# A change to a kernel

A Trainium2 kernel in Tile for eight cores. Each change is traced through the code before it is run; then its result is given, and at the end why.

## The inputs

From the reference program:

~~~python
D_MODEL = 1024
BATCH = 1
SEQ = 512
DEPTH = 2
N_A_LAYERS = DEPTH // 2
N_B_LAYERS = DEPTH - N_A_LAYERS
SSM_EXPAND = 2
D_INNER = SSM_EXPAND * D_MODEL
SSM_HEAD_DIM = 64
SSM_HEADS = D_INNER // SSM_HEAD_DIM
SSM_GROUPS = 4
SSM_HEADS_PER_GROUP = SSM_HEADS // SSM_GROUPS
SSM_STATE = 128
SSM_CONV = 4
SSM_CHUNK = 128
SSM_CONV_DIM = D_INNER + 2 * SSM_GROUPS * SSM_STATE
SSM_IN_DIM = D_INNER + SSM_CONV_DIM + SSM_HEADS
ATT_HEAD_DIM = 64
ATT_HEADS = D_MODEL // (2 * ATT_HEAD_DIM)
ATT_V_DIM = 2 * ATT_HEAD_DIM
ATT_BLOCK = 128
K_DIM = ATT_HEADS * 2 * ATT_HEAD_DIM
V_TOTAL = ATT_HEADS * ATT_V_DIM
NUM_BUCKETS = 32
MAX_DISTANCE = 128
FFN_DIM = 256 * ((8 * D_MODEL // 3 + 255) // 256)
FFN_CONV = 3
EPS = 1e-6
kernel_name = 'yoco_mamba2_diffattn_convffn'
~~~

The reference program's inputs, by name, type and shape, before any split over the cores:

~~~text
x: bfloat16 [1, 512, 1024]
ssm_ln_g: bfloat16 [1, 1024]
ssm_in_w: bfloat16 [1, 1024, 5152]
ssm_conv_w: bfloat16 [1, 4, 3072]
ssm_conv_b: bfloat16 [1, 3072]
ssm_dt_bias: bfloat16 [1, 32]
ssm_a_log: bfloat16 [1, 32]
ssm_d: bfloat16 [1, 32]
ssm_norm_g: bfloat16 [1, 2048]
ssm_out_w: bfloat16 [1, 2048, 1024]
kv_ln_g: bfloat16 [1024]
kv_w: bfloat16 [1024, 2048]
k_norm_g: bfloat16 [64]
rel_bias: bfloat16 [32, 8]
attn_ln_g: bfloat16 [1, 1024]
q_w: bfloat16 [1, 1024, 1024]
q_norm_g: bfloat16 [1, 64]
lam_vecs: bfloat16 [1, 4, 64]
subln_g: bfloat16 [1, 128]
attn_out_w: bfloat16 [1, 1024, 1024]
ffn_ln_g: bfloat16 [2, 1024]
ffn_up_w: bfloat16 [2, 1024, 5632]
ffn_conv_w: bfloat16 [2, 3, 5632]
ffn_conv_b: bfloat16 [2, 5632]
ffn_down_w: bfloat16 [2, 2816, 1024]
~~~

## The kernel

This version passes the check below.

~~~python
import math
import numpy as np
import concourse.bass as bass
import concourse.tile as tile
from concourse import mybir
BF = mybir.dt.bfloat16
H = mybir.dt.float16
F32 = mybir.dt.float32
I32 = mybir.dt.int32
A = mybir.ActivationFunctionType
M = mybir.AluOpType
X = mybir.AxisListType.X
C8 = ("core_a", "core_b", "hbm")
GROUPS = [list(range(8))]
EPS = 1e-6
LAM_INIT = 0.8 - 0.6 * math.exp(-0.3)
MAGIC = float(0x5F3759DF)
NEG = -30000.0
NCH = 2
TC = 512 // NCH
TS = TC // 8
NB = TC // 128
FT = [(0, 128), (128, 128), (256, 96)]
def input_shard_spec():
    return {
        "ssm_out_w": (None, C8, None),
        "ssm_norm_g": (None, C8),
        "ssm_dt_bias": (None, C8),
        "ssm_a_log": (None, C8),
        "ssm_d": (None, C8),
        "rel_bias": (None, C8),
        "q_w": (None, None, C8),
        "attn_out_w": (None, C8, None),
        "ffn_down_w": (None, C8, None),
    }
def _bucket(dist):
    n = np.maximum(dist, 0)
    nf = np.maximum(n, 1).astype(np.float32)
    large = 16 + (np.log(nf / np.float32(16)) / np.float32(math.log(8.0)) * np.float32(16)).astype(np.int32)
    return np.where(n < 16, n, np.minimum(large, 31))
def _constants():
    i = np.arange(128)
    ident = np.eye(128, dtype=np.float16)
    triu = (i[:, None] <= i[None, :]).astype(np.float16)
    maskgt = (i[:, None] > i[None, :]).astype(np.float16)
    ones = np.ones((128, 128), np.float16)
    blk = (i[:, None] // 64 == i[None, :] // 64).astype(np.float16)
    c16 = np.concatenate([ident, triu, maskgt, ones, blk], axis=1)
    m = np.arange(384)
    dist = 255 - m
    oh = np.zeros((32, 384), np.float16)
    oh[_bucket(dist), m] += 1
    oh[31, :] -= 1
    oh[:, dist < 0] = 0
    rowmask = np.where(dist < 0, NEG, 0.0).astype(np.float16)
    pad = np.zeros((128, 768), np.float16)
    pad[:32, :384] = oh
    pad[:, 384:] = rowmask[None]
    return np.concatenate([c16, pad], axis=1)
def kernel(tc: tile.TileContext, ins: dict, outs: list) -> None:
    nc = tc.nc
    V, S, P, T = nc.vector, nc.scalar, nc.gpsimd, nc.tensor
    E = mybir.EngineType
    out = outs[0]
    pid = nc.sync.partition_id()
    cdram = nc.inline_tensor(_constants(), name="kconst")
    with tc.sbuf_pool(name="wt", bufs=1) as wp, tc.sbuf_pool(name="wk", bufs=2) as kp, tc.psum_pool(
        name="ps", bufs=1
    ) as pp, tc.tile_pool(name="dr", bufs=1, space=bass.MemoryType.DRAM) as dp, tc.manual_schedule(
        engines={E.PE, E.DVE, E.Activation, E.SP}
    ):
        def mm(name):
            return pp.tile([128, 512], F32, name=name, tag="mm", bufs=4)
        def sx(name, shape=(128, 512), dtype=F32):
            return pp.tile(list(shape), dtype, name=name, tag="sx", bufs=4)
        def bc(ap, shape):
            return ap.to_broadcast(shape)
        def wload(dst, src):
            nc.sync.dma_start(out=dst, in_=src.rearrange("(k p) c -> p k c", p=128))
        xt = wp.tile([NCH * TS, 1024], BF, name="xt")
        nc.sync.dma_start(
            out=xt[:], in_=ins["x"][0].rearrange("(c r t) d -> r c t d", c=NCH, r=8)[bass.ds(pid, 1)].rearrange(
                "o c t d -> (o c) t d"
            )
        )
        kc = wp.tile([128, 1408], H, name="kc")
        nc.scalar.dma_start(out=kc[:, 0:640], in_=cdram[:, 0:640])
        ident, triu, maskgt, ones, blk = (kc[:, j * 128:(j + 1) * 128] for j in range(5))
        onehot, rowmask = kc[0:32, 640:1024], kc[:, 1024:1408]
        g0t = wp.tile([8, 128], BF, name="g0t")
        nc.scalar.dma_start(out=g0t[:], in_=ins["ssm_ln_g"][0].rearrange("(k p) -> k p", p=128))
        win = wp.tile([128, 8, 772], BF, name="win")
        gpo = (pid // 2) * 128
        ssm_in = ins["ssm_in_w"][0]
        pr = wp.tile([128, 704], BF, name="pr")
        V.memset(pr[:], 0.0)
        epst = wp.tile([128, 1], F32, name="epst")
        V.memset(epst[:], EPS)
        cw, cb = ins["ssm_conv_w"][0], ins["ssm_conv_b"]
        bv = wp.tile([128, 12], BF, name="bv")
        for j, nm in enumerate(("ssm_dt_bias", "ssm_a_log", "ssm_d")):
            P.dma_start(out=bv[:, 4 * j:4 * j + 4], in_=ins[nm][0:1, :].to_broadcast([128, 4]))
        wload(win[:, :, 768:772], ssm_in[:, bass.ds(pid * 4 + 5120, 4)])
        wload(win[:, :, 512:640], ssm_in[:, bass.ds(gpo + 4096, 128)])
        for q, n, src in ((0, 4, cw), (4, 1, cb)):
            nc.sync.dma_start(
                out=pr[q:q + n, 352:608].rearrange("k (h c) -> k h c", h=2),
                in_=src[:, 2048:3072].rearrange("k (h c) -> k h c", h=2)[:, :, bass.ds(gpo, 128)],
            )
            nc.sync.dma_start(out=pr[q:q + n, 0:256], in_=src[:, bass.ds(pid * 256, 256)])
        wload(win[:, :, 640:768], ssm_in[:, bass.ds(gpo + 4608, 128)])
        wload(win[:, :, 256:512], ssm_in[:, bass.ds(pid * 256 + 2048, 256)])
        gt = wp.tile([37, 128], BF, name="gt")
        def grow(r0, n, src):
            nc.sync.dma_start(out=gt[r0:r0 + n, :], in_=src)
        gate_n = [0]
        def gate(ap):
            gate_n[0] += 1
            t = wp.tile([1, 16], H, name=f"gate{gate_n[0]}")
            nc.sync.dma_start(out=t[:], in_=ap)
        wup, wdn = [None, None], [None, None]
        def load_ffn(l):
            u = wp.tile([128, 8, 704], BF, name=f"wup{l}")
            for h in range(2):
                wload(u[:, :, 352 * h:352 * h + 352], ins["ffn_up_w"][l][:, bass.ds(pid * 352 + 2816 * h, 352)])
            d = wp.tile([128, 3, 1024], BF, name=f"wdn{l}")
            dw = ins["ffn_down_w"][l]
            nc.sync.dma_start(out=d[:, 0:2, :], in_=dw[0:256, :].rearrange("(k p) c -> p k c", p=128))
            nc.sync.dma_start(out=d[0:96, 2, :], in_=dw[256:352, :])
            wup[l] = u
            wdn[l] = d
        wout = wp.tile([128, 2, 1024], BF, name="wout")
        wqkvh = wp.tile([128, 8, 384], H, name="wqkvh")
        wouth = wp.tile([128, 2, 1024], H, name="wouth")
        wo = wp.tile([128, 1024], BF, name="wo")
        lv = wp.tile([128, 4, 64], BF, name="lv")
        rb = wp.tile([32, 1], BF, name="rb")
        idb = wp.tile([128, 128], BF, name="idb")
        V.tensor_copy(idb[:], ident)
        S.preload_act_table_set("natural_log_exp_and_others")
        spare = []
        def fill(n=1):
            for _ in range(min(n, len(spare))):
                spare.pop(0)()
        pend = []
        def flush():
            while pend:
                pend.pop(0)()
        def table(name):
            S.preload_act_table_set(name)
        LNEXP, SILU = "natural_log_exp_and_others", "silu_and_others"
        def rsqrt(v, shape, name):
            y = kp.tile(shape, F32, name=name + "y")
            a = kp.tile(shape, F32, name=name + "a")
            V.tensor_scalar(y[:].bitcast(I32), v.bitcast(I32), -0.5, MAGIC, M.mult, M.add)
            for _ in range(2):
                V.tensor_tensor(a[:], y[:], y[:], M.mult)
                V.scalar_tensor_tensor(a[:], a[:], -0.5, v, M.mult, M.mult)
                V.scalar_tensor_tensor(y[:], a[:], 1.5, y[:], M.add, M.mult)
                flush()
            return y
        def rsqrt_act(v, shape, name, dtype=F32, **kw):
            y = kp.tile(shape, F32, name=name + "l", bufs=1)
            S.activation(y[:], v, A.Ln, **kw)
            z = kp.tile(shape, dtype, name=name + "e", bufs=1)
            S.activation(z[:], y[:], A.Exp, scale=-0.5)
            return z
        g0p = sx("g0p", (128, 8), BF)
        T.transpose(g0p[:], g0t[:], idb[0:8, 0:8])
        g0 = wp.tile([128, 8], F32, name="g0")
        V.tensor_copy(g0[:], g0p[:])
        xp = sx("xp", (128, 8, NCH * TS), BF)
        for k in range(8):
            T.transpose(xp[:, k, :], xt[:, k * 128:(k + 1) * 128], idb[0:NCH * TS, 0:NCH * TS])
        xres = [wp.tile([128, 8, TS], F32, name=f"xres{c}") for c in range(NCH)]
        xalls = [None] * NCH
        xgs = [None] * NCH
        sqs = [None] * NCH
        def norm1(c, gain):
            xr = xres[c]
            sq = kp.tile([128, 8, TS], BF, name="sq")
            S.activation(sq[:], xr[:], A.Square)
            xg = xr
            if gain is not None:
                xg = kp.tile([128, 8, TS], F32, name="xg")
                V.tensor_tensor(xg[:], xr[:], bc(gain.unsqueeze(2), [128, 8, TS]), M.mult)
            sqs[c], xgs[c] = sq, xg
        def norm2(c, act=False):
            sq, xg = sqs[c], xgs[c]
            ss = sx("ss")
            for k in range(8):
                T.matmul(ss[:, :TS], ones, sq[:, k, :], start=k == 0, stop=k == 7)
            if act:
                r = rsqrt_act(ss[:, :TS], [128, TS], "nr", bias=epst[:], scale=1.0 / 1024)
            else:
                v = kp.tile([128, TS], F32, name="nv")
                V.tensor_scalar(v[:], ss[:, :TS], 1.0 / 1024, EPS, M.mult, M.add)
                r = rsqrt(v[:], [128, TS], "nr")
            xh = kp.tile([128, 8, TS], H, name="xh")
            V.tensor_tensor(xh[:], xg[:], bc(r[:].unsqueeze(1), [128, 8, TS]), M.mult)
            xall = kp.tile([128, 8, 8, TS], H, name="xall")
            with tc.collective(replica_groups=GROUPS, shared_outs=[xall[:]], sems=1, stream=c) as cc:
                inc = cc.remote_dma_broadcast_einops(
                    xall[:].rearrange("p r k t -> p r (k t)"),
                    xh[:].rearrange("p k t -> p (k t)"),
                    remote_sem=cc.sems[0],
                    repeat="R p f -> S p R f",
                )
                cc.wait_inc(cc.sems[0], inc, acquire=[xall[:]])
            xalls[c] = xall
        recs = [None] * NCH
        def exchange(c, snd, width, dtype):
            rec = kp.tile([128, 8, width], dtype, name="rec", tag="rec")
            with tc.collective(replica_groups=GROUPS, shared_outs=[rec[:]], sems=1, stream=c) as cc:
                inc = cc.remote_dma_broadcast_einops(
                    rec[:], snd[:], remote_sem=cc.sems[0], rearrange="R p S f -> S p R f"
                )
                cc.wait_inc(cc.sems[0], inc, acquire=[rec[:]])
            recs[c] = rec
        def project(snd, lhs, rhs):
            n = len(rhs)
            def part(ps, dd, ks):
                for j in range(2):
                    for k in ks:
                        T.matmul(ps[:, j * TC:(j + 1) * TC], lhs(k, 2 * dd + j), rhs[k], start=k == 0, stop=k == n - 1)
            def put(eng, ps, dd, j0, j1):
                o = snd[:, :, (2 * dd + j0) * TS:(2 * dd + j1) * TS].rearrange("p s (j t) -> p j s t", t=TS)
                i = ps[:, j0 * TC:j1 * TC].rearrange("p (j s t) -> p j s t", s=8, t=TS)
                if eng is S:
                    S.copy(o, i)
                else:
                    V.tensor_copy(o, i)
            for dd in range(3):
                ps = mm("pj")
                part(ps, dd, range(n))
                put(S, ps, dd, 0, 2)
            for j, eng in ((0, V), (1, S)):
                ps = mm("pj")
                for k in range(n):
                    T.matmul(ps[:, j * TC:(j + 1) * TC], lhs(k, 6 + j), rhs[k], start=k == 0, stop=k == n - 1)
                put(eng, ps, 3, j, j + 1)
        def reduce_add(c, rec):
            sm = sx("sm")
            for r in range(8):
                T.matmul(sm[:, :TC], ident, rec[:, r, 0:TC], start=r == 0, stop=r == 7)
            xr = xres[c][:].rearrange("p k t -> p (k t)")
            V.tensor_tensor(xr, xr, sm[:, :TC], M.add)
        def warm(n):
            ps = sx("warm")
            for _ in range(n):
                T.matmul(ps[:], ident, kc[:, 0:512], start=True, stop=True)
        for c in range(NCH):
            V.tensor_copy(xres[c][:], xp[:, :, c * TS:(c + 1) * TS])
            norm1(c, g0[:])
            norm2(c, act=True)
            warm(4 if c == 0 else 2)
        par = wp.tile([128, 6, 48], F32, name="par")
        pcols = [(0, 128), (128, 128), (256, 96), (352, 128), (480, 128), (608, 96)]
        pssm = [0, 1, 3, 4]
        def params(b, r0, r1):
            o, n = pcols[b]
            tp = sx("tp", (128, 48), BF)
            T.transpose(tp[0:n, 0:r1], pr[0:r1, o:o + n], idb[0:r1, 0:r1])
            V.tensor_copy(par[0:n, b, r0:r1], tp[0:n, r0:r1])
        dsm = wp.tile([128, 18, 128], H, name="dsm")
        bvf = wp.tile([128, 12], F32, name="bvf")
        aneg = wp.tile([128, 4], F32, name="aneg")
        dch = wp.tile([128, 2], F32, name="dch")
        def sdiag(i):
            for k in range(4):
                V.tensor_scalar(dsm[:, 4 * i + k, :], ident, par[:, pssm[i], k:k + 1], None, M.mult)
        def dskip():
            for i in range(2):
                V.tensor_scalar(dsm[:, 16 + i, :], ident, dch[:, i:i + 1], None, M.mult)
        for i in (2, 3, 0, 1):
            params(pssm[i], 0, 5)
        sdiag(2)
        V.tensor_copy(bvf[:], bv[:])
        S.activation(aneg[:], bvf[:, 4:8], A.Exp)
        for j in range(2):
            dv = bvf[64 * j:64 * j + 64, 8:12].rearrange("p (t j) -> p t j", j=2)[:, :, j]
            V.tensor_copy(dch[64 * j:64 * j + 64, :], dv)
        idf = wp.tile([4, 4], F32, name="idf")
        V.tensor_copy(idf[:], ident[0:4, 0:4])
        g = wp.tile([128, 37], F32, name="g")
        dff = wp.tile([128, 36, 128], H, name="dff")
        def gains():
            gp = sx("gp", (128, 38), BF)
            T.transpose(gp[:, 0:37], gt[:], idb[0:37, 0:37])
            V.tensor_copy(g[:], gp[:, 0:37])
        def fold_out():
            for k in range(2):
                V.tensor_scalar(wouth[:, k, :], wout[:, k, :], g[:, 32 + k:33 + k], None, M.mult)
        def fdiag(l, b, k):
            o, n = pcols[b]
            return lambda: V.tensor_scalar(
                dff[0:n, 18 * l + 3 * b + k, 0:n],
                ident[0:n, 0:n],
                par[0:n, b, 32 + 3 * l + k:33 + 3 * l + k],
                None,
                M.mult,
            )
        gate(xalls[0][0:1, 7, 7, 0:16])
        wload(win[:, :, 0:256], ssm_in[:, bass.ds(pid * 256, 256)])
        nc.sync.dma_start(out=wout[:], in_=ins["ssm_out_w"][0].rearrange("(k p) c -> p k c", p=128))
        grow(0, 16, ins["ffn_ln_g"].rearrange("l (k p) -> (l k) p", p=128))
        grow(32, 2, ins["ssm_norm_g"][0].rearrange("(k p) -> k p", p=128))
        grow(16, 8, ins["kv_ln_g"][:].rearrange("(k p) -> k p", p=128))
        grow(24, 8, ins["attn_ln_g"][0].rearrange("(k p) -> k p", p=128))
        grow(34, 1, ins["subln_g"][:, :])
        for h in range(2):
            nc.sync.dma_start(out=gt[35:36, 64 * h:64 * h + 64], in_=ins["q_norm_g"][0:1, :])
            nc.sync.dma_start(out=gt[36:37, 64 * h:64 * h + 64], in_=ins["k_norm_g"][:].unsqueeze(0))
        for q, n, src in (
            (32, 6, ins["ffn_conv_w"].rearrange("l k c -> (l k) c")),
            (38, 2, ins["ffn_conv_b"]),
        ):
            nc.sync.dma_start(
                out=pr[q:q + n, :].rearrange("k (h c) -> k h c", h=2),
                in_=src.rearrange("k (h c) -> k h c", h=2)[:, :, bass.ds(pid * 352, 352)],
            )
        load_ffn(0)
        sue = wp.tile([128, 4, 3 + 512], H, name="sue")
        V.memset(sue[:, :, 0:3], 0.0)
        sxb = wp.tile([128, 4, 512], H, name="sxb")
        dt = wp.tile([128, 4, 4], F32, name="dt")
        a16 = wp.tile([128, 4, 4], H, name="a16")
        st32 = wp.tile([128, 4, 64], F32, name="st32")
        st16 = wp.tile([128, 4, 64], H, name="st16")
        dec = wp.tile([128, 4, 4, 128], H, name="dec")
        ebc = wp.tile([128, 4, 4, 128], H, name="ebc")
        wde = wp.tile([128, 4, 4], F32, name="wde")
        dtw = [None] * NCH
        def steps(c):
            dq = sx("dq")
            for k in range(8):
                T.matmul(dq[0:4, :TC], win[:, k, 768:772], xalls[c][:, :, k, :], start=k == 0, stop=k == 7)
            dqs = kp.tile([4, TC], F32, name="dqs")
            V.tensor_copy(dqs[:], dq[0:4, :TC])
            dtw[c] = dqs
        def steps2(c):
            dqs = dtw[c]
            w = sx("dtw")
            bl = slice(c * NB, c * NB + NB)
            for b in range(NB):
                T.transpose(w[:, 4 * b:4 * b + 4], dqs[:, b * 128:b * 128 + 128], idf[:])
            shp = [128, NB, 4]
            d = kp.tile(shp, F32, name="dtr")
            V.tensor_tensor(
                d[:],
                w[:, 0:4 * NB].rearrange("p (n h) -> p n h", h=4),
                bc(bvf[:, 0:4].unsqueeze(1), shp),
                M.add,
            )
            na = kp.tile(shp, F32, name="dna")
            V.scalar_tensor_tensor(na[:], d[:], -1.0, d[:], M.mult, M.min)
            S.activation(na[:], na[:], A.Exp)
            S.activation(na[:], na[:], A.Ln, bias=1.0)
            V.scalar_tensor_tensor(dt[:, bl, :], d[:], 0.0, na[:], M.max, M.add)
            V.scalar_tensor_tensor(a16[:, bl, :], dt[:, bl, :], -1.0, bc(aneg[:].unsqueeze(1), shp), M.mult, M.mult)
            dtw[c] = w
        ams = [None] * 4
        def decay0(n):
            am = kp.tile([128, 4, 128], H, name="am")
            V.tensor_tensor(
                am[:],
                bc(maskgt.unsqueeze(1), [128, 4, 128]),
                bc(a16[:, n, :].unsqueeze(2), [128, 4, 128]),
                M.mult,
            )
            ams[n] = am
        def decay(n):
            am = ams[n]
            eb = sx("eb")
            for h in range(4):
                T.matmul(eb[:, h * 128:h * 128 + 128], bc(a16[:, n, h:h + 1], [128, 128]), triu, start=True, stop=True)
            S.activation(ebc[:, n].rearrange("p h l -> p (h l)"), eb[:], A.Exp)
            sg = sx("sg")
            for h in range(4):
                T.matmul(sg[:, h * 128:h * 128 + 128], am[:, h, :], triu, start=True, stop=True)
            S.activation(dec[:, n].rearrange("p h l -> p (h l)"), sg[:], A.Exp)
            w, b = dtw[n // NB], n % NB
            T.matmul(w[:, 16 + 4 * b:20 + 4 * b], maskgt, a16[:, n, :], start=True, stop=True)
        def decay2(c):
            bl = slice(c * NB, c * NB + NB)
            wv = wde[:, bl, :].rearrange("p n h -> p (n h)")
            S.activation(wv, dtw[c][:, 16:16 + 4 * NB], A.Exp)
            V.tensor_tensor(wde[:, bl, :], wde[:, bl, :], dt[:, bl, :], M.mult)
        def mamba(c):
            xall = xalls[c]
            t0 = c * TC
            def inproj(c0):
                ps = mm("ip")
                for k in range(8):
                    T.matmul(ps[:, :TC], win[:, k, c0:c0 + 128], xall[:, :, k, :], start=k == 0, stop=k == 7)
                return ps
            def pre(i):
                ps = inproj(256 + 128 * i)
                S.copy(sue[:, i, 3 + t0:3 + t0 + TC], ps[:, :TC])
            def conv(i):
                cv = mm("cv")
                for k in range(4):
                    T.matmul(cv[:, :TC], dsm[:, 4 * i + k, :], sue[:, i, t0 + k:t0 + k + TC], start=k == 0, stop=k == 3)
                S.activation(sxb[:, i, t0:t0 + TC], cv[:, :TC], A.Silu, bias=par[:, pssm[i], 4:5])
            gz = kp.tile([128, 2, TC], H, name="gz")
            if c == 0:
                steps(0)
                sdiag(3)
                pre(2)
                steps2(0)
                steps(1)
                decay0(0)
                decay0(1)
                pre(3)
                decay(0)
                steps2(1)
                pre(0)
                decay(1)
                decay0(2)
                decay0(3)
                sdiag(0)
                decay2(0)
                pre(1)
                decay(2)
                sdiag(1)
                dskip()
                decay(3)
                decay2(1)
                z0 = inproj(0)
                gains()
                for b in range(6):
                    params(b, 32, 40)
                z1 = inproj(128)
                table(SILU)
                fold_out()
                fill(6)
            else:
                pre(2)
                pre(3)
                table(LNEXP)
                yield
                pre(0)
                pre(1)
                yield
                table(SILU)
                z0 = inproj(0)
                z1 = inproj(128)
            conv(2)
            conv(3)
            for i, ps in enumerate((z0, z1)):
                S.activation(gz[:, i, :], ps[:, :TC], A.Silu)
            yield
            mts = []
            for b in range(NB):
                n = c * NB + b
                tl = slice(n * 128, n * 128 + 128)
                cb_ = sx("cb")
                T.matmul(cb_[:, 0:128], sxb[:, 2, tl], sxb[:, 3, tl], start=True, stop=True)
                cbm = kp.tile([128, 128], H, name="cbm")
                V.tensor_tensor(cbm[:], cb_[:, 0:128], triu, M.mult)
                mt = kp.tile([128, 4, 128], H, name="mt")
                V.tensor_tensor(mt[:], dec[:, n], bc(cbm[:].unsqueeze(1), [128, 4, 128]), M.mult)
                mts.append(mt)
            conv(0)
            conv(1)
            yield
            y2 = kp.tile([128, 2, TC], H, name="y2")
            xs = []
            for b in range(NB):
                n = c * NB + b
                tl = slice(n * 128, n * 128 + 128)
                xtk = sx("xtk", (128, 3, 128), H)
                for j in (2, 0, 1):
                    T.transpose(xtk[:, j, :], sxb[:, j, tl], ident)
                xts = kp.tile([128, 3, 128], H, name="xts")
                S.copy(xts[:], xtk[:])
                xv = xts[:, 0:2, :].rearrange("p j (q d) -> p (j q) d", d=64)
                xw = cx = None
                bt = xts[:, 2, :]
                if n < 3:
                    xw = kp.tile([128, 4, 64], H, name="xw")
                    V.tensor_tensor(xw[:], xv, bc(wde[:, n, :].unsqueeze(2), [128, 4, 64]), M.mult)
                xdt = kp.tile([128, 4, 64], H, name="xdt")
                V.tensor_tensor(xdt[:], xv, bc(dt[:, n, :].unsqueeze(2), [128, 4, 64]), M.mult)
                if n > 0:
                    cx = kp.tile([128, 4, 128], H, name="cx")
                    V.tensor_tensor(cx[:], ebc[:, n], bc(sxb[:, 3, tl].unsqueeze(1), [128, 4, 128]), M.mult)
                xs.append((xw, bt, xdt, cx))
            yield
            def update(n, sv):
                if n == 0:
                    S.copy(st16[:], sv)
                    V.tensor_copy(st32[:], sv)
                else:
                    V.tensor_tensor(st32[:], st32[:], bc(ebc[:, n, :, 127:128], [128, 4, 64]), M.mult)
                    V.tensor_tensor(st32[:], st32[:], sv, M.add)
                    V.tensor_copy(st16[:], st32[:])
            for b in range(NB):
                n = c * NB + b
                tl = slice(n * 128, n * 128 + 128)
                xw, bt, xdt, cx = xs[b]
                sv = None
                if n < 3:
                    sps = sx("sps")
                    T.matmul(sps[:, 0:256], bt, xw[:].rearrange("p h d -> p (h d)"), start=True, stop=True)
                    sv = sps[:, 0:256].rearrange("p (h d) -> p h d", h=4)
                yps = mm("yps")
                for h in range(4):
                    yo = yps[64 * (h % 2):64 * (h % 2) + 64, (h // 2) * 128:(h // 2) * 128 + 128]
                    T.matmul(yo, dsm[:, 16 + h // 2, 64 * (h % 2):64 * (h % 2) + 64], sxb[:, h // 2, tl], start=True, stop=False)
                    T.matmul(yo, xdt[:, h, :], mts[b][:, h, :], start=False, stop=n == 0)
                    if n > 0:
                        T.matmul(yo, st16[:, h, :], cx[:, h, :], start=False, stop=True)
                if n in (0, 2):
                    update(n, sv)
                def gated():
                    V.tensor_tensor(
                        y2[:, :, b * 128:b * 128 + 128],
                        yps[:, 0:256].rearrange("p (i l) -> p i l", i=2),
                        gz[:, :, b * 128:b * 128 + 128],
                        M.mult,
                    )
                if n == 3:
                    pend.append(gated)
                else:
                    gated()
                if n == 1:
                    update(n, sv)
                yield
            flush()
            ysq = kp.tile([128, 2, TC], BF, name="ysq")
            S.activation(ysq[:], y2[:], A.Square)
            W = TC + 2 * TS
            sndi = kp.tile([128, 8, W // 2], I32, name="sndm", tag="snd")
            snd = sndi[:].bitcast(H)
            project(snd, lambda k, d: wouth[:, k, d * 128:d * 128 + 128], [y2[:, 0, :], y2[:, 1, :]])
            ssy = sx("ssy")
            for i in range(2):
                T.matmul(ssy[:, :TC], ones, ysq[:, i, :], start=i == 0, stop=i == 1)
            V.tensor_copy(sndi[:, :, TC // 2:W // 2].bitcast(F32), ssy[:, :TC].rearrange("p (s t) -> p s t", s=8))
            exchange(c, sndi, W // 2, I32)
        g16s = [None] * NCH
        def group_scale(c):
            W = TC + 2 * TS
            reci = recs[c]
            rec = reci[:].bitcast(H)
            rs = reci[:, :, TC // 2:W // 2].bitcast(F32).rearrange("p (g j) t -> p g j t", j=2)
            gv = kp.tile([128, 4, TS], F32, name="gv")
            V.tensor_tensor(gv[:], rs[:, :, 0, :], rs[:, :, 1, :], M.add)
            g16 = rsqrt_act(gv[:], [128, 4, TS], "gr", H, bias=epst[:], scale=1.0 / 512)
            rs2 = kp.tile([128, 8, TC], H, name="rs2", tag="rs2", bufs=1)
            for r in range(8):
                V.tensor_tensor(
                    rs2[:, r, :].rearrange("p (k t) -> p k t", k=8),
                    rec[:, r, 0:TC].rearrange("p (k t) -> p k t", k=8),
                    bc(g16[:, r // 2, :].unsqueeze(1), [128, 8, TS]),
                    M.mult,
                )
            recs[c] = rs2
        fue = [None, None]
        def ffn(l, c):
            xall = xalls[c]
            t0 = c * TC
            pbi = 38 + l
            if c == 0:
                fue[l] = wp.tile([128, 6, 2 + 512], H, name=f"fue{l}", tag="fue")
                V.memset(fue[l][:, :, 0:2], 0.0)
            ue = fue[l]
            hid = kp.tile([128, 3, TC], H, name="hid")
            def up(m):
                o, n = FT[m]
                ps = mm("up")
                for j in range(2):
                    for k in range(8):
                        T.matmul(
                            ps[0:n, j * TC:(j + 1) * TC],
                            wup[l][:, k, 352 * j + o:352 * j + o + n],
                            xall[:, :, k, :],
                            start=k == 0,
                            stop=k == 7,
                        )
                uv = ue[0:n, :, 2 + t0:2 + t0 + TC].rearrange("p (j m) t -> p j m t", j=2)[:, :, m, :]
                S.copy(uv, ps[0:n, :].rearrange("p (j t) -> p j t", j=2))
            def conv(m):
                o, n = FT[m]
                cv = mm("fcv")
                for j in range(2):
                    b = m + 3 * j
                    for k in range(3):
                        T.matmul(
                            cv[0:n, j * TC:(j + 1) * TC],
                            dff[0:n, 18 * l + 3 * b + k, 0:n],
                            ue[0:n, b, t0 + k:t0 + k + TC],
                            start=k == 0,
                            stop=k == 2,
                        )
                sg = kp.tile([128, TC], H, name="fsg", bufs=3)
                S.activation(sg[0:n, :], cv[0:n, 0:TC], A.Silu, bias=par[0:n, m, pbi:pbi + 1])
                def gating():
                    V.scalar_tensor_tensor(
                        hid[0:n, m, :], cv[0:n, TC:2 * TC], par[0:n, m + 3, pbi:pbi + 1], sg[0:n, :], M.add, M.mult
                    )
                if m == 2:
                    pend.append(gating)
                else:
                    gating()
            if l == 0 and c == 0:
                table(LNEXP)
            up(0)
            yield
            up(1)
            yield
            if c == 0:
                table(SILU)
            conv(0)
            yield
            up(2)
            yield
            conv(1)
            yield
            conv(2)
            yield
            flush()
            snd = kp.tile([128, 8, TC], H, name="sndf", tag="snd")
            project(
                snd,
                lambda k, d: wdn[l][0:FT[k][1], k, d * 128:d * 128 + 128],
                [hid[0:n, m, :] for m, (o, n) in enumerate(FT)],
            )
            exchange(c, snd, TC, H)
        kT = wp.tile([128, 512], H, name="kT")
        vt = wp.tile([128, 4, 128], H, name="vt")
        lam = wp.tile([128, 1], F32, name="lam")
        sgl = wp.tile([128, 1], F32, name="sgl")
        qkgc = wp.tile([128, 1], F32, name="qkgc")
        dbias = wp.tile([128, 256], H, name="dbias")
        lams = wp.tile([128, 2], F32, name="lams")
        wqkv = wp.tile([128, 8, 384], BF, name="wqkv")
        def load_attention():
            wload(wqkv[:, :, 0:128], ins["q_w"][0])
            wload(wqkv[:, :, 128:256], ins["kv_w"][:, bass.ds(pid * 128, 128)])
            wload(wqkv[:, :, 256:384], ins["kv_w"][:, bass.ds(pid * 128 + 1024, 128)])
            nc.sync.dma_start(out=kc[:, 640:1408], in_=cdram[:, 640:1408])
            nc.sync.dma_start(
                out=lv[:].rearrange("p a b -> p (a b)"),
                in_=ins["lam_vecs"][0].rearrange("a b -> (a b)").unsqueeze(0).to_broadcast([128, 256]),
            )
            nc.sync.dma_start(out=rb[:], in_=ins["rel_bias"][:, :])
            nc.sync.dma_start(out=wo[:], in_=ins["attn_out_w"][0])
        def bias_tile():
            rbp = sx("rbp")
            T.matmul(rbp[:, :384], bc(rb[:], [32, 128]), onehot, start=True, stop=True)
            rrow = wp.tile([128, 384], H, name="rrow")
            V.tensor_tensor(rrow[:], rbp[:, :384], rowmask, M.add)
            rdr = dp.tile([128 * 384], H, name="rdr")
            nc.sync.dma_start(out=rdr[:].rearrange("(p f) -> p f", p=128), in_=rrow[:])
            nc.sync.dma_start(
                out=dbias[:], in_=rdr[127:127 + 128 * 383].rearrange("(q w) -> q w", w=383)[:, 0:256]
            )
            V.tensor_scalar(sgl[:], g[:, 34:35], 1.0 - LAM_INIT, None, M.mult)
            V.scalar_tensor_tensor(qkgc[:], g[:, 35:36], 0.125, g[:, 36:37], M.mult, M.mult)
            lamt = wp.tile([128, 2, 64], F32, name="lamt")
            lv2 = lv[:].rearrange("p (a b) d -> p a b d", b=2)
            V.tensor_tensor(lamt[:], lv2[:, :, 0, :], lv2[:, :, 1, :], M.mult)
            V.tensor_reduce(lams[:], lamt[:], X, M.add)
        def fold_qkv(k, a, b, gi):
            return lambda: V.tensor_scalar(wqkvh[:, k, a:b], wqkv[:, k, a:b], g[:, gi + k:gi + k + 1], None, M.mult)
        def attention(c):
            xall = xalls[c]
            def chan(dst, o):
                for k in range(8):
                    T.matmul(dst, wqkvh[:, k, o:o + 128], xall[:, :, k, :], start=k == 0, stop=k == 7)
            if c == 0:
                table(LNEXP)
            ps = mm("qk")
            chan(ps[:, 0:TC], 0)
            chan(ps[:, TC:2 * TC], 128)
            sq = kp.tile([128, 2 * TC], BF, name="qsq")
            S.activation(sq[:], ps[:], A.Square)
            if c == 0:
                lame = wp.tile([128, 2], F32, name="lame")
                S.activation(lame[:], lams[:], A.Exp)
                V.tensor_tensor(lam[:], lame[:, 1:2], lame[:, 0:1], M.subtract)
                V.tensor_scalar(lam[:], lam[:], -LAM_INIT, None, M.add)
            pv = mm("pv")
            chan(pv[:, 0:TC], 256)
            yield
            ssq = sx("ssq")
            T.matmul(ssq[:], blk, sq[:], start=True, stop=True)
            r = rsqrt_act(ssq[:], [128, 2 * TC], "qr", bias=epst[:], scale=1.0 / 64)
            vv = kp.tile([128, TC], H, name="vv")
            V.tensor_copy(vv[:], pv[:, 0:TC])
            vp = sx("vp", (128, 2, 128), H)
            for b in range(NB):
                T.transpose(vp[:, b, :], vv[:, b * 128:b * 128 + 128], ident)
            S.copy(vt[:, c * NB:c * NB + NB, :], vp[:])
            V.tensor_tensor(kT[:, c * TC:(c + 1) * TC], ps[:, TC:2 * TC], r[:, TC:2 * TC], M.mult)
            qT = kp.tile([128, TC], H, name="qT")
            V.scalar_tensor_tensor(qT[:], ps[:, 0:TC], qkgc[:], r[:, 0:TC], M.mult, M.mult)
            yield
            es, ds = [], []
            for b in range(NB):
                n = c * NB + b
                w = (n + 1) * 128
                for j in range(2):
                    lg = mm("lg")
                    h = slice(64 * j, 64 * j + 64)
                    T.matmul(lg[:, 0:w], qT[h, b * 128:b * 128 + 128], kT[h, 0:w], start=True, stop=False)
                    bw = min(w, 256)
                    T.matmul(lg[:, w - bw:w], ident, dbias[:, 256 - bw:256], start=False, stop=True)
                    mx = kp.tile([128, 1], F32, name="mx", bufs=4)
                    V.tensor_reduce(mx[:], lg[:, 0:w], X, M.max, negate=True)
                    e = kp.tile([128, 512], H, name="e", bufs=4)
                    s = kp.tile([128, 1], F32, name="s", bufs=4)
                    S.activation(e[:, 0:w], lg[:, 0:w], A.Exp, bias=mx[:], accum_out=s[:])
                    es.append(e)
                    ds.append(s)
            yield
            op = sx("op")
            for b in range(NB):
                n = c * NB + b
                dg = kp.tile([128, 2, 128], H, name="dg")
                for j in range(2):
                    s = ds[2 * b + j]
                    V.reciprocal(s[:], s[:])
                    if j == 0:
                        V.tensor_scalar(dg[:, j, :], ident, s[:], None, M.mult)
                    else:
                        V.tensor_scalar(dg[:, j, :], ident, s[:], lam[:], M.mult, M.mult)
                pt = sx("pt")
                for k in range(n + 1):
                    for j in range(2):
                        T.matmul(
                            pt[:, k * 128:k * 128 + 128],
                            es[2 * b + j][:, k * 128:k * 128 + 128],
                            dg[:, j, :],
                            start=j == 0,
                            stop=j == 1,
                        )
                pts = kp.tile([128, 512], H, name="pts")
                w = (n + 1) * 128
                if b == 0:
                    S.copy(pts[:, 0:w], pt[:, 0:w])
                else:
                    h = w // 2
                    S.copy(pts[:, 0:h], pt[:, 0:h])
                    V.tensor_copy(pts[:, h:w], pt[:, h:w])
                yield
                for k in range(n + 1):
                    T.matmul(
                        op[:, b * 128:b * 128 + 128], vt[:, k, :], pts[:, k * 128:k * 128 + 128], start=k == 0, stop=k == n
                    )
            osq = kp.tile([128, TC], BF, name="osq")
            S.activation(osq[:], op[:, 0:TC], A.Square)
            yield
            oss = sx("oss")
            T.matmul(oss[:, 0:TC], ones, osq[:], start=True, stop=True)
            ro = rsqrt_act(oss[:, 0:TC], [128, TC], "ro", bias=epst[:], scale=1.0 / 128)
            oT = kp.tile([128, TC], H, name="oT")
            V.scalar_tensor_tensor(oT[:], op[:, 0:TC], sgl[:], ro[:], M.mult, M.mult)
            yield
            snd = kp.tile([128, 8, TC], H, name="snda", tag="snd")
            project(snd, lambda k, d: wo[:, d * 128:d * 128 + 128], [oT[:]])
            exchange(c, snd, TC, H)
        def final(c):
            rec = recs[c]
            sm = sx("sm")
            for r in range(8):
                T.matmul(sm[:, :TC], ident, rec[:, r, 0:TC], start=r == 0, stop=r == 7)
            xb = kp.tile([128, 8 * TS], BF, name="xb")
            V.tensor_tensor(xb[:], xres[c][:].rearrange("p k t -> p (k t)"), sm[:, :TC], M.add)
            xpt = sx("xpt", (128, 2, 128), BF)
            for k in range(8):
                q = k // 2
                T.transpose(xpt[TS * q:TS * q + TS, k % 2, :], xb[:, k * TS:(k + 1) * TS], idb[:])
            fo = kp.tile([128, 256], BF, name="fo")
            V.tensor_copy(fo[:], xpt[:].rearrange("p k d -> p (k d)"))
            fin = kp.tile([128, 8, 256], BF, name="fin", tag="xall")
            with tc.collective(replica_groups=GROUPS, shared_outs=[fin[:]], sems=1, stream=c) as cc:
                inc = cc.remote_dma_broadcast_einops(fin[:], fo[:], remote_sem=cc.sems[0], repeat="R p f -> S p R f")
                cc.wait_inc(cc.sems[0], inc, acquire=[fin[:]])
            for q in range(4):
                (nc.sync, nc.scalar)[q % 2 if c else 0].dma_start(
                    out=out[0, c * TC:(c + 1) * TC, q * 256:(q + 1) * 256].rearrange("(r t) f -> t r f", t=TS),
                    in_=fin[TS * q:TS * q + TS, :, :],
                )
        def run(stage, *hooks):
            i = 0
            for i, _ in enumerate(stage):
                for at, call in hooks:
                    if at == i:
                        call()
        def resid(c, gain):
            def go():
                reduce_add(c, recs[c])
                norm1(c, gain)
            return go
        def after(c, act=False):
            return lambda: norm2(c, act)
        def seq(*calls):
            def go():
                for f in calls:
                    f()
            return go
        g1, g3 = g[:, 0:8], g[:, 8:16]
        load_attention()
        load_ffn(1)
        spare += [fdiag(0, b, k) for b in (0, 3, 1, 4, 2, 5) for k in range(3)]
        run(mamba(0), (4, lambda: fill(6)))
        run(
            mamba(1),
            (0, lambda: fill(6)),
            (1, lambda: group_scale(0)),
            (3, resid(0, g1)),
            (6, after(0)),
        )
        spare += [fold_qkv(k, a, b, gi) for k in range(8) for a, b, gi in ((0, 128, 24), (128, 384, 16))]
        run(
            ffn(0, 0),
            (0, lambda: fill(4)),
            (1, lambda: group_scale(1)),
            (2, resid(1, g1)),
            (4, after(1)),
        )
        bias_tile()
        att = [None] * NCH
        def begin(c):
            att[c] = attention(c)
            next(att[c])
        run(
            ffn(0, 1),
            (0, resid(0, None)),
            (1, after(0)),
            (2, lambda: fill(len(spare))),
            (5, lambda: begin(0)),
        )
        spare += [fdiag(1, b, k) for b in (0, 3, 1, 4, 2, 5) for k in range(3)]
        run(att[0], (0, lambda: fill(6)), (1, resid(1, None)), (2, after(1, True)), (4, lambda: fill(4)))
        f1 = ffn(1, 0)
        run(
            attention(1),
            (0, lambda: fill(4)),
            (1, resid(0, g3)),
            (2, after(0, True)),
            (3, lambda: fill(len(spare))),
            (4, lambda: next(f1)),
            (5, lambda: next(f1)),
        )
        run(f1, (1, resid(1, g3)), (2, after(1)))
        run(ffn(1, 1), (4, lambda: final(0)))
        final(1)
~~~

## The check

Each version is built for the chip and then run in the instruction-level simulator with its race detector on. The run must end, and the outputs must be finite and agree with the reference within bounds. A version can fail by a data race, a semaphore race, a deadlock, NaN or inf, wrong values, a read of memory that it has not written, or a refusal by the build. The simulator fills memory that was never written with NaN and refuses most reads of bytes that still belong to an earlier tile. Tile gives a tile its slot at its first write; tiles of one tag take their slots in the order in which the code first writes them, while other ready work may be reordered; a deadlock over slots is found when the kernel is built.

## Change 1, to the kernel above

~~~diff
--- before.py
+++ after.py
@@ -100,6 +100,17 @@
         bv = wp.tile([128, 12], BF, name="bv")
         for j, nm in enumerate(("ssm_dt_bias", "ssm_a_log", "ssm_d")):
             P.dma_start(out=bv[:, 4 * j:4 * j + 4], in_=ins[nm][0:1, :].to_broadcast([128, 4]))
+        gt = wp.tile([37, 128], BF, name="gt")
+        def grow(r0, n, src):
+            P.dma_start(out=gt[r0:r0 + n, :], in_=src)
+        grow(0, 16, ins["ffn_ln_g"].rearrange("l (k p) -> (l k) p", p=128))
+        grow(32, 2, ins["ssm_norm_g"][0].rearrange("(k p) -> k p", p=128))
+        grow(16, 8, ins["kv_ln_g"][:].rearrange("(k p) -> k p", p=128))
+        grow(24, 8, ins["attn_ln_g"][0].rearrange("(k p) -> k p", p=128))
+        grow(34, 1, ins["subln_g"][:, :])
+        for h in range(2):
+            P.dma_start(out=gt[35:36, 64 * h:64 * h + 64], in_=ins["q_norm_g"][0:1, :])
+            P.dma_start(out=gt[36:37, 64 * h:64 * h + 64], in_=ins["k_norm_g"][:].unsqueeze(0))
         wload(win[:, :, 768:772], ssm_in[:, bass.ds(pid * 4 + 5120, 4)])
         wload(win[:, :, 512:640], ssm_in[:, bass.ds(gpo + 4096, 128)])
         for q, n, src in ((0, 4, cw), (4, 1, cb)):
@@ -110,9 +121,6 @@
             nc.sync.dma_start(out=pr[q:q + n, 0:256], in_=src[:, bass.ds(pid * 256, 256)])
         wload(win[:, :, 640:768], ssm_in[:, bass.ds(gpo + 4608, 128)])
         wload(win[:, :, 256:512], ssm_in[:, bass.ds(pid * 256 + 2048, 256)])
-        gt = wp.tile([37, 128], BF, name="gt")
-        def grow(r0, n, src):
-            nc.sync.dma_start(out=gt[r0:r0 + n, :], in_=src)
         gate_n = [0]
         def gate(ap):
             gate_n[0] += 1
@@ -183,7 +191,7 @@
             xg = xr
             if gain is not None:
                 xg = kp.tile([128, 8, TS], F32, name="xg")
-                V.tensor_tensor(xg[:], xr[:], bc(gain.unsqueeze(2), [128, 8, TS]), M.mult)
+                P.tensor_tensor(xg[:], xr[:], bc(gain.unsqueeze(2), [128, 8, TS]), M.mult)
             sqs[c], xgs[c] = sq, xg
         def norm2(c, act=False):
             sq, xg = sqs[c], xgs[c]
@@ -303,14 +311,7 @@
         gate(xalls[0][0:1, 7, 7, 0:16])
         wload(win[:, :, 0:256], ssm_in[:, bass.ds(pid * 256, 256)])
         nc.sync.dma_start(out=wout[:], in_=ins["ssm_out_w"][0].rearrange("(k p) c -> p k c", p=128))
-        grow(0, 16, ins["ffn_ln_g"].rearrange("l (k p) -> (l k) p", p=128))
-        grow(32, 2, ins["ssm_norm_g"][0].rearrange("(k p) -> k p", p=128))
-        grow(16, 8, ins["kv_ln_g"][:].rearrange("(k p) -> k p", p=128))
-        grow(24, 8, ins["attn_ln_g"][0].rearrange("(k p) -> k p", p=128))
-        grow(34, 1, ins["subln_g"][:, :])
-        for h in range(2):
-            nc.sync.dma_start(out=gt[35:36, 64 * h:64 * h + 64], in_=ins["q_norm_g"][0:1, :])
-            nc.sync.dma_start(out=gt[36:37, 64 * h:64 * h + 64], in_=ins["k_norm_g"][:].unsqueeze(0))
+        load_ffn(0)
         for q, n, src in (
             (32, 6, ins["ffn_conv_w"].rearrange("l k c -> (l k) c")),
             (38, 2, ins["ffn_conv_b"]),
@@ -319,7 +320,6 @@
                 out=pr[q:q + n, :].rearrange("k (h c) -> k h c", h=2),
                 in_=src.rearrange("k (h c) -> k h c", h=2)[:, :, bass.ds(pid * 352, 352)],
             )
-        load_ffn(0)
         sue = wp.tile([128, 4, 3 + 512], H, name="sue")
         V.memset(sue[:, :, 0:3], 0.0)
         sxb = wp.tile([128, 4, 512], H, name="sxb")
@@ -427,13 +427,10 @@
                 decay(3)
                 decay2(1)
                 z0 = inproj(0)
-                gains()
-                for b in range(6):
-                    params(b, 32, 40)
                 z1 = inproj(128)
                 table(SILU)
+                gains()
                 fold_out()
-                fill(6)
             else:
                 pre(2)
                 pre(3)
@@ -463,6 +460,9 @@
                 mts.append(mt)
             conv(0)
             conv(1)
+            if c == 0:
+                for b in range(6):
+                    params(b, 32, 40)
             yield
             y2 = kp.tile([128, 2, TC], H, name="y2")
             xs = []
@@ -804,12 +804,13 @@
             return go
         g1, g3 = g[:, 0:8], g[:, 8:16]
         load_attention()
-        load_ffn(1)
         spare += [fdiag(0, b, k) for b in (0, 3, 1, 4, 2, 5) for k in range(3)]
         run(mamba(0), (4, lambda: fill(6)))
+        gate(recs[0].bitcast(H)[0:1, 7, 0:16])
+        load_ffn(1)
         run(
             mamba(1),
-            (0, lambda: fill(6)),
+            (0, lambda: fill(len(spare))),
             (1, lambda: group_scale(0)),
             (3, resid(0, g1)),
             (6, after(0)),
@@ -820,7 +821,7 @@
             (0, lambda: fill(4)),
             (1, lambda: group_scale(1)),
             (2, resid(1, g1)),
-            (4, after(1)),
+            (3, after(1)),
         )
         bias_tile()
         att = [None] * NCH
~~~

### Trace

1. The hunks in order.
 - `gt` and `grow` move above the `wload`s. The eight gain loads and both halves of rows 35 and 36 are now issued by `P.dma_start`.
 - The old `gt`/`grow` definition is removed.
 - `norm1`: the `xg` product goes from `V` to `P` (SBUF tiles `xres`, `g0`/`g`, tag `xg`, 2 slots).
 - After `gate(xalls[0]...)`: `load_ffn(0)` now precedes the `pr` rows 32 to 39 loads, and the old gain loads are gone.
 - `mamba`, c == 0: `gains()` sits after `table(SILU)`. The six `params(b, 32, 40)` leave, and so does `fill(6)`.
 - The six `params` return after `conv(1)` (PSUM tag `sx`, 4 slots).
 - `load_ffn(1)` moves after `run(mamba(0))`, behind a new `gate(recs[0].bitcast(H)[0:1, 7, 0:16])`. The mamba(1) hook 0 becomes `fill(len(spare))`.
 - `ffn(0, 0)`: `after(1)` moves from hook 4 to hook 3.

2. `gt` on the Pool queue. Rows written: 0-15, 16-23, 24-31, 32-33, 34, then 35 and 36 in two 64-column halves. That is 37 rows, all 128 columns. `T.transpose(gp[:, 0:37], gt[:], ...)` reads exactly those. Source and tile are both loaded without any transpose, and `gt` is BF as it was under the SP load, where a cast would not have been legal. The DMA page allows plain copies from GpSimd. The tile name is defined before its first use, and nothing else refers to `grow` later. No byte is left unwritten.

3. `P.tensor_tensor(xg[:], xr[:], bc(gain.unsqueeze(2), ...), M.mult)`. Does any operand lie in PSUM, which the Trainium skill (PSUM) denies to GpSimd? `xr` is `xres[c]`, a `wp` tile. The gain is `g0[:]`, or `g[:, 0:8]` / `g[:, 8:16]`, also `wp` tiles filled by `V.tensor_copy` from PSUM. `xg` is a `kp` tile. All are SBUF F32, [128, 8, 32], with a zero step on the last dim of the gain. The operands are legal.

4. Ordering around that product. `xr` is written by `V.tensor_tensor(xr, xr, sm...)` or by the initial `V.tensor_copy`, read by Pool, and rewritten by DVE in the next `reduce_add`. Those are tracked tile accesses between two engines, so waits are generated in both directions. `xg` is written by Pool and read by `V.tensor_tensor(xh[:], xg[:], ...)`. The third use of tag `xg` (c = 0, g1) needs the first to be released by its `xh` read in the first `norm2(0)`, long before. Pool does not read what Pool wrote, so the warning about consecutive Pool instructions on different Q7 cores does not arise.

5. Could Pool block behind a collective? Pool is absent from the `manual_schedule` set, so its order is the scheduler's. Suppose a receipt wait sits on Pool: `xg` of c = 1 would then wait for collective 0. Collective 0 needs `xh` of c = 0 on every core, which needs `xg` of c = 0, issued earlier. The chain runs forward: product, `xh`, send, receipt. The engine that carries `cc.wait_inc` is not printed. No edge runs backwards in the printed lines.

6. SP order after `gate(xalls[0]...)`: `win` 0:256, `wout`, `load_ffn(0)`, then `pr` rows 32-39. `pr` was zeroed by `V.memset`, so rows 5-31 are defined in `params(b, 32, 40)`, which transposes rows 0:40. The earlier `params(pssm[i], 0, 5)` read rows 0:5 only and do not depend on the later loads. Moving `load_ffn(0)` ahead changes only timing.

7. `gains()` before `fold_out()`. `fold_out` reads `g[:, 32:34]`, written by `V.tensor_copy(g[:], gp[:, 0:37])` directly before on the same queue under a tracked dependency. PSUM slots: `z0` and `z1` hold two of four `mm` slots, and `conv(2)`, `conv(3)` take the other two before the Silu reads of `z0`, `z1`, exactly four. `gp` takes an `sx` slot. The two `dtw` tiles were last read by `decay2(0)` and `decay2(1)`, which precede it. No slot cycle.

8. The six `tp` tiles after `conv(1)`. The earlier `sx` uses are two `cb_`, each read by `cbm` on DVE. Then `tp` 0..5: PE transposes, DVE copies. `tp` 4 waits for the DVE copy of `tp` 0, which waits only for its own transpose; DVE reaches it after two `cbm`/`mt` pairs whose inputs PE issued earlier. `xtk` then follows, released by `S.copy`. Does `conv(0)` or `conv(1)` need these columns? They read `par[:, pssm[i], 4:5]`, column 4; the new copies write columns 32:40. No.

9. The consumers of `par` 32:40. Yields of mamba(0): index 0 after `gz`, 1 after `params`, 2 after `xs`, 3 and 4 for the two blocks. The first `fdiag` calls run at hook 4, after `params` in trace order. Count: 18 entries; hook 4 takes 6, mamba(1) hook 0 takes `len(spare)` = 12, evaluated when the lambda runs. So all 18 are written before `ffn(0, 0)` reads `dff`. Had the old `fill(6)` stayed, it would have read `par` unwritten; it was removed. Next, 16 `fold_qkv` entries: 4 at `ffn(0, 0)` hook 0, 12 at `ffn(0, 1)` hook 2, before `begin(0)` at hook 5. The count closes.

10. The new gate. After `run(mamba(0))` the generator is exhausted, so `exchange(0, sndi, W // 2, I32)` has set `recs[0] = rec`; `group_scale(0)` replaces it only later. Width: W = 256 + 64 = 320, so `rec` is I32 [128, 8, 160], and as H it is [128, 8, 320]. `[0:1, 7, 0:16]` is in range and goes to a [1, 16] H tile. The receipt is taken with `acquire=[rec[:]]`. One question remains: every other use writes `reci[:].bitcast(H)` on an access pattern, while here `.bitcast` is called on the tile itself. Whether the tile object carries that method is not printed. This stays open as a build risk.

11. Does SP waiting on `rec` 0 stall something `rec` 0 needs? Everything mamba(0) needs loaded on SP, and `load_attention()` too, is issued before the gate. Later SP work is `load_ffn(1)`, `bias_tile` and `final`. `wup[1]`, `wdn[1]` are set in Python before `ffn(1, 0)` is created. The slot of `rec` 0 is reused by the third exchange, which tracks the gate's read like the `group_scale` reads. No cycle. Growth is one 32-byte row, so no space sum is due.

12. `after(1)` at hook 3. In `ffn(0, 0)` the yields are up 0, up 1, conv 0, up 2, conv 1, conv 2. Hook 2 runs `resid(1, g1)`, which sets `sqs[1]`, `xgs[1]`; hook 3 reads them. `rsqrt` calls `flush()`, and `pend` is empty since `gating` is queued only at m == 2. On `mm`, conv 1 needs the slot of up 0, freed by `S.copy`. The new `xall` takes the slot last read by mamba(1). `ffn(0, 0)` uses `xalls[0]`, untouched.

13. Weighing. Data flow, slot order, counts and engine legality close. The riskiest new access is the `rec` read in the second gate. Its data are covered by `acquire=[rec[:]]` and its bounds by 320 ≥ 16, but the direct `.bitcast` on the tile remains a possible build refusal. The other new access, the Pool product, is closed by SBUF operands and tracked dependencies. The forecast is a pass, with a build refusal as the likeliest alternative.

Verdict before the run: it passes the check (chance of passing: 77 in 100).

### Result

The version passed the check.

## Why change 1 passed

A near version read memory that it had not written, or went out of bounds:

~~~text
concourse.bass_interp.WorkerFailure: Worker process crashed during simulation: 1 (exit code 1), 2 (exit code 1), 3 (exit code 1), 4 (exit code 1), 5 (exit code 1), 6 (exit code 1), 7 (exit code 1), 8 (exit code 1)
Worker 1 raised RuntimeError: Attempt to read data for sbuf tensor dff_254 (id: 43) accessed memory that's uninitialized
(The other workers' errors are in this exception's `raised`, and on stderr.)
~~~

From that version to this one:

~~~diff
--- before.py
+++ after.py
@@ -811,5 +811,5 @@
         run(
             mamba(1),
-            (0, lambda: fill(6)),
+            (0, lambda: fill(len(spare))),
             (1, lambda: group_scale(0)),
             (3, resid(0, g1)),
~~~

The easiest place to break is the supply of `dff`. Of the 18 `fdiag` entries in `spare`, six used to be taken by the `fill(6)` after `fold_out()`. Change 1 drops that call, rightly: the six `params(b, 32, 40)` that write the `par` columns `fdiag` reads now come after `conv(1)`. The hook `fill(6)` at index 4 of `run(mamba(0), ...)` takes b = 0 and 3. `fill(len(spare))` at index 0 of mamba(1) takes the other 12, so all are written before `ffn(0, 0)`.

The near version has `fill(6)` there. That reaches only b = 1 and 4 and leaves six, for b = 2 and 5. Hook 0 of `ffn(0, 0)`, `fill(4)`, writes `dff` indices 6, 7, 8 and 15. `conv(2)` then reads 16 and 17, which the queue reaches only in `ffn(0, 1)`. The message, an uninitialised read of `dff_254`, gives no index, but these two are the only `dff` indices that version reads before their writer.

The rule comes from the code and the message: `fill` runs at most n entries in list order, and a read traced before its writer meets unwritten bytes. In the kernel before change 1 the extra `fill(6)` made 6 + 6 + 6 = 18.

On a chip. No chip run of this version is shown, and a pass in the simulator leaves that open.

The trace in hindsight. The forecast was right. Step 9 decided it: "hook 4 takes 6, mamba(1) hook 0 takes `len(spare)` = 12", 18 in all.

Step 1 is false at "eight gain loads and both halves": there are five `grow` calls and four half-row loads, nine DMAs.

The pass settles step 10's open doubt: `recs[0].bitcast(H)` on the tile builds. Step 10 left this to a line not printed. Step 5 also took it that some engine carries `cc.wait_inc`; by default it executes nothing and holds no engine, so Pool is not held by it.

To carry over. When one call that drains a deferred-work list is removed, recount the entries left at every later drain, in list order, and match each against the first instruction that reads what it writes.
